# A change to a kernel

A Trainium2 kernel in raw Bass. Each change is traced through the code before it is run; then its result is given, and at the end why.

## The inputs

From the reference program:

~~~python
D_MODEL = 2048
BATCH = 1
SEQ = 256
DEPTH = 2
CTX_LEN = 256
GRID_W = 64
D_MIX = D_MODEL
HEAD_DIM = 128
ATTN_W = D_MIX // 2
N_HEADS = ATTN_W // HEAD_DIM
N_KV_HEADS = 2
GQA_GROUP = N_HEADS // N_KV_HEADS
KV_W = N_KV_HEADS * HEAD_DIM
POOL_W = D_MIX // 4
POOL_WINDOWS = (2, 4, 8, 16)
POOL_GROUPS = len(POOL_WINDOWS)
POOL_GC = POOL_W // POOL_GROUPS
FOURIER_W = D_MIX - ATTN_W - POOL_W
FOURIER_GROUPS = 4
FOURIER_GC = FOURIER_W // FOURIER_GROUPS
OFF_Q = 0
OFF_K = OFF_Q + ATTN_W
OFF_V = OFF_K + KV_W
OFF_POOL = OFF_V + KV_W
OFF_FOURIER = OFF_POOL + POOL_W
OFF_GATE = OFF_FOURIER + FOURIER_W
IN_W = OFF_GATE + D_MIX
Q_BLOCK = 128
ROPE_THETA = 10000.0
AXIS_ROT = HEAD_DIM // 2
EPS = 1e-6
CHUNK = 64
N_EVEN = (DEPTH + 1) // 2
N_ODD = DEPTH // 2
ROPE_THETA_2 = 500000.0
NORM_EPS = 1e-5
A_HEADS = 8
A_HEAD_DIM = 128
A_ROPE_DIM = A_HEAD_DIM // 4
A_NOPE_DIM = A_HEAD_DIM - A_ROPE_DIM
A_V_DIM = 128
A_WIDTH = A_HEADS * A_V_DIM
A_Q_RANK = 512
A_KV_RANK = 256
def setup_inputs(seed=0):
    out = dict(first_inputs(seed))
    for name, value in second_inputs(seed + 1).items():
        if name != "x":
            out[name + "_2"] = value
    return out
def setup_inputs(seed=0):
    import zlib
    import numpy as np
    out = dict(_drawn_inputs(seed))
    spreads = {}
    factors = {'ctx': 2.764,
     'ada_b': 3.637,
     'norm_g': 4.535,
     'q_norm_g': 8.0,
     'k_norm_g': 8.0,
     'pool_scale': 6.022,
     'norm_xattn_2': 8.0,
     'norm_mem_2': 8.0,
     'final_norm_2': 8.079,
     'dsa_cq_norm_2': 3.866,
     'dsa_ckv_norm_2': 8.0,
     'dsa_kidx_norm_2': 3.577,
     'rwkv_w2_2': 3.572,
     'rwkv_a0_2': 3.548,
     'rwkv_k_k_2': 8.0,
     'rwkv_k_a_2': 6.28,
     'rwkv_ln_w_2': 6.966,
     'rwkv_ln_b_2': 7.308,
     's5_lam_re_2': 64.0,
     's5_lam_im_2': 22.056,
     's5_log_dt_2': 25.08,
     's5_b_re_2': 30.808,
     's5_b_im_2': 31.312,
     's5_c_re_2': 30.896,
     's5_c_im_2': 30.944,
     's5_b_glu_2': 39.678,
     'norm_ffn_2': 4.637}
    for name, (base, spread) in spreads.items():
        noise = np.random.default_rng([zlib.crc32(name.encode()), seed]).standard_normal(out[name].shape)
        drawn = base * np.exp(spread * noise) if base else spread * noise
        out[name] = jnp.asarray(drawn.astype(out[name].dtype))
    for name, factor in factors.items():
        out[name] = (out[name] * factor).astype(out[name].dtype)
    return out
~~~

## The kernel

This version passes the check below. Parts that the changes do not touch are left out, as marked.

~~~python
import numpy as np
# ... lines 2 to 7 stand in the diff
ACT = mybir.ActivationFunctionType
ALU = mybir.AluOpType
AX = mybir.AxisListType
P = 128
RING = 3
# ... lines 13 to 15 left out
class Sig:
    def __init__(self, sem):
        self.sem, self.n, self.at = sem, 0, {}
    def up(self, key=None, by=1):
        self.n += by
        if key is not None:
            self.at[key] = self.n
        return self.sem, by
    def of(self, key):
        return self.sem, self.at.get(key, 1)
    def now(self):
        return self.sem, self.n
class Port:
    def __init__(self, do):
        self.do, self.met = do, {}
    def wait_ge(self, sem, value):
        if value > self.met.get(sem.name, 0):
            self.met[sem.name] = value
            self.do.wait_ge(sem, value)
# ... lines 35 to 40 left out
class Banks:
    def __init__(self, banks):
        self.banks, self.i, self.free = banks, 0, [None] * len(banks)
    def take(self, sig, key):
        j = self.i % len(self.banks)
        self.i += 1
        was, self.free[j] = self.free[j], (sig, key)
        return self.banks[j], (was[0].of(was[1]) if was else (sig.sem, 0))
    def part(self, a, b):
        p = Banks(self.banks[a:b])
        p.free = self.free[a:b]
        return p
def together(*steps):
    left = list(steps)
    while left:
        for g in list(left):
            if next(g, left) is left:
                left.remove(g)
def r3(ap, k):
    return ap.rearrange("p (k t) -> p k t", k=k)
class K:
    def __init__(self, nc, ctx, D, at, cat):
        self.D = D
        sem = lambda n: Sig(ctx.enter_context(nc.semaphore(n)))
        self.tile, self.prod = sem("tile_done"), sem("product_done")
        self.hi, self.lo, self.lo2 = sem("w_high"), sem("w_low"), sem("w_low_pool")
        self.act, self.dve, self.gps = sem("act_result"), sem("dve_result"), sem("pool_result")
# ... lines 68 to 75 stand in the diff
        self.nc = nc
        self.ring = self.place("ring", 0, RING * SLAB).rearrange("p (r n) -> p r n", r=RING)
        self.pcs = self.place("pieces", 12288, 4096 * NPC, FR)
# ... lines 79 to 92 left out
        self.sq = [self.scr[:, 1024:2048], self.scr[:, 3072:4096]]
# ... lines 94 to 96 left out
        self.at, self.cat = at, cat
        self.plan()
    def place(self, name, word, words, dt=F):
        return self.nc.alloc_sbuf_tensor_at(name, [P, words], dt, offset=self.base + 4 * word)[:, :]
    def col(self, n, i=None):
        a, w = self.at[n]
# ... lines 103 to 115 stand in the diff
    def plan(self):
        D = self.D
        self.slabs, self.piece, self.raw, self.first, self.out_by = [], [], {}, {}, []
# ... lines 119 to 146 left out
        for l in range(2):
            for s in (1, 0):
                wi = lambda a, b: [D["win"][l * 18 + i] for i in range(a, b)]
                full = l == 0 or s == 0
                if full:
                    gates(("gate", l, s), wi(10, 18), 3 if (l, s) == (0, 1) else 4)
                    for i in range(4):
                        gates(("pool" if i < 2 else "four", l, s, i % 2), wi(6 + i, 7 + i), 2 * (i % 2))
# ... lines 155 to 165 left out
        for l in range(2):
            if l:
                gemm("odin", [D["odin"][i] for i in range(8)])
# ... lines 169 to 202 left out
def sp_weights(K):
    sp = K.sp
    for i, (src, n) in enumerate(K.slabs):
# ... lines 206 to 221 left out
        sp.do.dma_start(K.ring[:, i % RING, 0:n], src).then_inc(*K.landed[i % RING].up(i, 16))
def weights_of(K, p):
    src, kt, nw, j, i = K.piece[p]
    ap, landed = K.slab_at(i)
    return ap.rearrange("p (k n) -> p k n", k=kt)[:, :, j * P:(j + 1) * P], kt, landed
def act_feed(K, to):
    a = K.a
    while K.fed["a"] < to:
        K.fed["a"] += 1
        p = K.fed["a"]
        w, kt, landed = weights_of(K, p)
        a.wait_ge(*landed)
# ... lines 234 to 239 left out
def dve_feed(K, to):
    v = K.v
    while K.fed["v"] < to:
        K.fed["v"] += 1
        p = K.fed["v"]
        w, kt, landed = weights_of(K, p)
        s = slice(0, min(kt, 8))
        v.wait_ge(*landed)
# ... lines 248 to 251 left out
        v.do.tensor_tensor(lo[:, s, :], w[:, s, :], hi[:, s, :].bitcast(F), ALU.subtract).then_inc(*K.lo.up(p))
def pool_feed(K, to):
    g = K.g
    while K.fed["g"] < to:
        K.fed["g"] += 1
        p = K.fed["g"]
        w, kt, landed = weights_of(K, p)
        if kt < 16:
            continue
        s = slice(8, 16)
        g.wait_ge(*landed)
        if p >= NPC:
            g.wait_ge(*K.tile.of(p - NPC))
        g.wait_ge(*K.hi.of((p, 1)))
        hi, lo = K.parts_of(p)
        g.do.tensor_tensor(lo[:, s, :], w[:, s, :], hi[:, s, :].bitcast(F), ALU.subtract).then_inc(*K.lo2.up(p))
def ahead(K, p):
    return p if p in K.stop or p + 1 == len(K.piece) else p + 1
def pe_tile(K, p, op, opkey, freed, side=None, every=4, order=None):
# ... lines 271 to 297 left out
def in_fours(a):
    return a.rearrange("p (k r) -> p k r", r=4)
# ... lines 300 to 319 left out
def dve_part(K, op, opkey, k, src):
    K.v.wait_ge(*K.act.of((*opkey, k)))
    K.v.do.tensor_tensor(part(op, 1, k, src), src, part(op, 0, k, src).bitcast(F), ALU.subtract).then_inc(*K.dve.up((*opkey, k)))
def pe_norm(K, key, kt):
    pe = K.pe
    b, was = K.xb.take(K.act, (*key, "std"))
    K.bank[key] = b
    pe.wait_ge(*was)
    for k in range(kt):
        pe.wait_ge(*(K.dve if k % 2 else K.act).of((*key, "sq", k)))
        t = pe.do.matmul(b[:, 0:256], K.ones, K.sq[k // 4 % 2][:, k % 4 * 256:k % 4 * 256 + 256], start=k == 0, stop=k == kt - 1)
        if k % 4 == 3 or k == kt - 1:
            t.then_inc(*K.prod.up((*key, "sq", k // 4)))
def act_norm_sum(K, key, src, kt, D, eps):
    a = K.a
    for k in range(0, kt, 2):
        if k >= 8:
            a.wait_ge(*K.prod.of((*key, "sq", k // 4 - 2)))
        a.do.activation(K.sq[k // 4 % 2][:, k % 4 * 256:k % 4 * 256 + 256], src(k), ACT.Square).then_inc(*K.act.up((*key, "sq", k)))
    a.wait_ge(*K.prod.of((*key, "sq", (kt - 1) // 4)))
    a.do.activation(K.rstd, K.bank[key][:, 0:256], ACT.Sqrt, bias=K.eps[eps], scale=1.0 / D).then_inc(*K.act.up((*key, "std")))
def dve_norm_sum(K, key, src, kt):
    v = K.v
    for k in range(1, kt, 2):
        if k >= 8:
            v.wait_ge(*K.prod.of((*key, "sq", k // 4 - 2)))
        v.do.tensor_tensor(K.sq[k // 4 % 2][:, k % 4 * 256:k % 4 * 256 + 256], src(k), src(k), ALU.mult).then_inc(*K.dve.up((*key, "sq", k)))
# ... lines 347 to 363 left out
def dve_shifted(K, op, opkey, k, y, shift):
    K.v.wait_ge(*K.act.of((*opkey, k)))
    K.v.do.scalar_tensor_tensor(out=half(op, 1, k), in0=y, scalar=shift(k), in1=half(op, 0, k).bitcast(F), op0=ALU.add,
                                op1=ALU.subtract).then_inc(*K.dve.up((*opkey, k)))
# ... lines 368 to 371 left out
        v.do.scalar_tensor_tensor(out=dst(k), in0=src(k), scalar=gain(k), in1=K.rstd, op0=ALU.mult,
                                  op1=ALU.mult).then_inc(*K.dve.up((*key, "y", k)))
def adder(K, key):
    return K.gps if key in (("nf", 0), ("nf", 1)) else K.dve
def act_square(K, key, k, src, z=0, gain=1.0):
# ... lines 377 to 379 left out
    a.do.activation(K.sqr[z][k % 2] if k else K.acc[z], src, ACT.Square, scale=gain).then_inc(*K.act.up((*key, "sq", k)))
def dve_square(K, key, k, z=0):
    v = K.v
    if k:
        v.wait_ge(*K.act.of((*key, "sq", k)))
# ... lines 385 to 387 left out
def pool_square(K, key, k):
    g = K.g
    g.wait_ge(*K.act.of((*key, "sq", k)))
    if k > 1:
        g.wait_ge(*K.gps.of((*key, "acc", k - 1)))
    g.do.tensor_tensor(K.acc[0], K.acc[0], K.sqr[0][k % 2], ALU.add).then_inc(*K.gps.up((*key, "acc", k)))
def pe_total(K, key, z=0):
    pe = K.pe
    b, was = K.xb.take(K.act, (*key, "std"))
    K.bank[key] = b
# ... lines 398 to 404 left out
def act_std(K, key, eps, dst):
    K.a.wait_ge(*K.prod.of((*key, "sum")))
    K.a.do.activation(dst, K.bank[key][:, 0:256], ACT.Sqrt, bias=K.eps[eps], scale=1.0 / 2048).then_inc(*K.act.up((*key, "std")))
def dve_rstd(K, key, dst):
    K.v.wait_ge(*K.act.of((*key, "std")))
    K.v.do.reciprocal(dst, dst).then_inc(*K.dve.up((*key, "rstd")))
def act_scaled(K, op, opkey, k, src, gain):
    K.a.do.activation(half(op, 0, k), src, ACT.Identity, scale=gain).then_inc(*K.act.up((*opkey, k)))
def dve_scaled(K, op, opkey, k, src, gain):
    K.v.wait_ge(*K.act.of((*opkey, k)))
    K.v.do.scalar_tensor_tensor(out=half(op, 1, k), in0=src, scalar=gain, in1=half(op, 0, k).bitcast(F), op0=ALU.mult,
                                op1=ALU.subtract).then_inc(*K.dve.up((*opkey, k)))
# ... lines 417 to 464 left out
def dve_max(K, h, n, qt, mask=None):
# ... lines 466 to 479 left out
def act_exp(K, h, n, qt, masked=False):
# ... lines 481 to 488 left out
    a.do.activation(h.p(n, qt), x, ACT.Exp, bias=st[:, 1:2], scale=SC, accum_out=st[:, 2:3]).then_inc(*K.act.up(h.key("ex", n, qt)))
# ... lines 490 to 499 left out
    K.X = r3(K.place("x1", K.low, 8192), 16)
    K.M = r3(K.place("m", o, 4096), 16)
    K.cst = K.place("const1", o + 4096, 1920)
    o += 4096 + 1920
    con = lambda n: K.cst[:, K.cat[n][0]:K.cat[n][0] + K.cat[n][1]]
    K.cos1, K.sin1, K.perm1, K.csc = con("cos1"), con("sin1"), con("perm1"), con("csc")
    K.cn, K.snneg = r3(con("cn"), 2), r3(con("snneg"), 2)
    ada = K.place("ada", o + 4736, 304)
    K.ada = [ada[:, 96 * i:96 * i + 96].rearrange("p (k s) -> p k s", s=2) for i in range(2)]
    K.sil = ada[:, 0:16]
    K.gsc = ada[:, 192:224].rearrange("p (k s) -> p k s", s=2)
    K.sc, K.sel = ada[:, 224:286], ada[:, 288:290]
    K.fgn = K.sil
    K.KT = r3(K.place("kt", o, 1024), 2)
    K.VT = K.place("vt", o + 1024, 1024).rearrange("p (t d) -> p t d", t=4)
    z = K.place("z", o + 2048, 1920)
    K.qb = [z[:, 256 * i:256 * i + 256] for i in range(3)]
    K.zb = [z[:, 640 * i:640 * i + 640] for i in range(3)]
    K.fw = K.place("fw", o + 3968, 512)
    K.r2 = K.place("r2", o + 4480, 256)
    scr = K.scr
    K.tq = scr[:, 0:256]
    K.tsq = [scr[:, 256:512], scr[:, 512:768]]
    K.row = scr[:, 768:1024]
    K.fb = [scr[:, 1024 + 256 * i:1280 + 256 * i] for i in range(4)]
    K.sg = [scr[:, 3072:3328], scr[:, 3328:3584]]
    K.ub = [scr[:, 2048 + 512 * i:2560 + 512 * i] for i in range(4)]
    K.vb = [scr[:, 1024:1280], scr[:, 1280:1536]]
# ... lines 528 to 533 left out
def act_start(K):
# ... lines 535 to 538 left out
    a.do.activation(K.sil, K.col("c"), ACT.Exp, scale=-1.0).then_inc(*K.act.up(("exp", 0)))
    a.wait_ge(*K.dve.of(("silu", 0)))
    a.do.activation(K.sil, K.col("c_ctx"), ACT.Exp, scale=-1.0).then_inc(*K.act.up(("exp", 1)))
# ... lines 542 to 566 left out
def pe_ada(K, l, c):
    pe, key = K.pe, ("ada", l, c)
    ap, landed = K.slab_at(K.raw[key])
    w = r3(ap, 16)
    b, was = K.xb.take(K.act, ("row", l, c))
    K.bank[key] = b
    pe.wait_ge(*landed)
# ... lines 574 to 593 left out
        K.turning = None
# ... lines 595 to 598 left out
        K.turning = K.fills[K.fill[p]]
# ... lines 600 to 658 left out
        v.do.scalar_tensor_tensor(out=K.M[:, k, :], in0=x_at(K, s)(k), scalar=K.gsc[:, k, s:s + 1], in1=K.rstd, op0=ALU.mult,
                                  op1=ALU.mult).then_inc(*K.dve.up(("n1", l, s, "y", k)))
# ... lines 661 to 844 left out
        v.do.scalar_tensor_tensor(out=m, in0=b, scalar=K.col(f"ps{l}", n), in1=m, op0=ALU.mult, op1=ALU.mult).then_inc(*K.dve.up(("pool3", *t)))
# ... lines 846 to 878 left out
    v.do.scalar_tensor_tensor(out=buf, in0=buf, scalar=gain, in1=K.r2, op0=ALU.mult, op1=ALU.mult).then_inc(*K.dve.up(("hnorm", *t, n)))
# ... lines 880 to 1143 left out
        K.turning = (0, c)
# ... lines 1145 to 1195 left out
    K.x = r3(K.place("x2", K.low, 4096), 16)
    K.mixw = K.place("mix", K.low + 4096, 4096)
    K.mix = r3(K.mixw, 16)
    o = K.rest
    K.opb = K.place("opb", o, 8192, FR)
    ev = K.place("even", o, 8960)
    K.R, K.KK, K.VV = (r3(ev[:, 2048 * i:2048 * i + 2048], 8) for i in range(3))
    K.LO = r3(ev[:, 6144:6912], 3)
    K.cq, K.ckv, K.kid, K.kro = r3(ev[:, 6912:7936], 4), r3(ev[:, 7936:8448], 2), ev[:, 8448:8704], ev[:, 8704:8960]
    K.spare = ev[:, 6912:8960]
    K.rr, K.omu = K.scr[:, 3072:3328], K.scr[:, 3328:3355]
    K.ht = [K.scr[:, 0:256], K.scr[:, 256:512]]
    q = 12288
    d = K.place("dsa", q + 8192, 7168)
    K.wk = d[:, 0:1024]
    K.ckvT = r3(d[:, 3072:3584], 2)
    K.q8, K.qi = r3(d[:, 1024:3072], 8), r3(d[:, 3584:5632], 8)
    K.SC, K.NEG = r3(d[:, 5632:6144], 2), r3(d[:, 6144:6656], 2)
    K.rot = [d[:, 6656 + 256 * i:6912 + 256 * i] for i in range(2)]
    dc, e = K.mixw[:, 2048:2820], K.scr
    K.dc, K.tab = dc, K.mixw[:, 2820:3844].rearrange("p (a b t) -> p a b t", a=2, b=2)
    K.permA, K.permI, K.inv, K.allow = dc[:, 0:P], dc[:, P:256], dc[:, 256:260], r3(dc[:, 260:772], 2)
    K.an, K.turns, K.iota = (e[:, 512 + 256 * i:768 + 256 * i] for i in range(3))
    K.sqd, K.rsd = [e[:, 1280 + 256 * i:1536 + 256 * i] for i in range(4)], [e[:, 2304 + 256 * i:2560 + 256 * i] for i in range(3)]
    K.sfi, K.wix = e[:, 3360:3362], r3(e[:, 3392:3424], 2)
    w = K.place("rwkv", q, 16384)
    i0 = K.piece[K.first["mixout", 0]][4]
    K.lent = {i0: ("kkn", 3), i0 + 1: ("oc", 3), i0 + 2: ("oc", 3)}
    lora, ra, rb = (K.ring[:, i % RING, :] for i in K.lent)
    eight = lambda a, k: r3(a[:, 512 * k:512 * k + 512], 8)
    K.lwA, K.aaA, K.kkA = ([eight(w, 4 * a + n) for n in range(4)] for a in range(3))
    K.by_chunk = [w[:, 2048 * a:2048 * a + 2048].rearrange("p (n i t) -> p i n t", n=4, i=8) for a in range(3)]
    K.L, K.Wi = w[:, 6144:6656], eight(w[:, 6656:7168], 0)
    K.Wp = w[:, 7168:7688].rearrange("p (i t) -> p i t", i=8)
    u = w[:, 8192:16384]
    K.LW = r3(lora[:, 0:3072], 3)
    K.A, K.RW = ([eight(u[:, a:a + 1024], d) for a in (7168, 0, 1024)] for d in range(2))
    K.BR, K.KA, K.KR = ([eight(u[:, a:a + 1536], d) for a in (2048, 5632)] for d in range(3))
    K.gg = [eight(u, 7 + n) for n in range(4)]
    K.gg_by = u[:, 3584:5632].rearrange("p (n i t) -> p i n t", n=4, i=8)
    K.VTc, K.BTc, K.KTc = ([eight(ra, 2 * a + d) for d in range(2)] for a in range(3))
    K.cmask = ra[:, 3584:4096]
    K.S, K.Ss, K.Rb, K.Ub = [eight(rb, d) for d in range(2)], eight(rb, 2), eight(rb, 3), eight(rb, 4)
    K.Pd, K.Qd, K.X0, K.X1, K.Tt, K.Px, K.oc, K.osq = (eight(K.scr, d) for d in range(8))
    K.rkb, K.T = ([eight(K.spare, 2 * d + a) for d in range(2)] for a in range(2))
    K.kksq = r3(w[:, 6144:8192], 8)
    K.rc = rc = K.place("rwkc", o + 8960, 1920)
    m = lambda d: rc[:, 64 * d:64 * d + 64]
    K.mU, K.mUi, K.u16, K.l16, K.l32, K.l64, K.i64 = (m(d) for d in range(7))
    K.b64, K.ind, K.spread = rc[:, 448:576], rc[:, 576:832].rearrange("p (i h) -> p i h", i=8), rc[0:32, 832:1856]
    st = K.place("rwks", o + 10880, 96)
    K.m8 = st[:, 64:96].rearrange("p (q n) -> p q n", q=2)
    K.osum, K.omean, K.ovar, K.onek = (st[:, 8 * d:8 * d + 8] for d in range(4))
    K.we = [st[:, 32 + 8 * d:40 + 8 * d] for d in range(3)]
# ... lines 1250 to 1345 left out
MAG = 12582912.0
# ... lines 1347 to 1410 left out
def dve_dsa_ahead(K, n):
    v, an, y, tab = K.v, K.an, K.turns, dsa_tables(K)
# ... lines 1413 to 1451 left out
    if n in (32, 33):
        key, buf, cos, sin = ((("rki",), K.kid, tab[2], tab[3]), (("rkr",), K.kro, tab[0], tab[1]))[n - 32]
# ... lines 1454 to 1476 left out
def pe_dsa_queries(K, name, n):
    pe = K.pe
    ap, landed = K.slab_at(K.raw[name])
# ... lines 1480 to 1503 left out
def pe_dsa(K):
# ... lines 1505 to 1530 left out
    ap, landed = K.slab_at(K.raw["ukuv"])
# ... lines 1532 to 1682 left out
def dve_select(K):
    v = K.v
    def of(qt):
        return K.SC[:, qt, :], K.m8[:, qt, :], *(K.scr[:, 1536 + 1024 * qt + 256 * i:1792 + 1024 * qt + 256 * i] for i in range(4))
    def at(key, qt):
# ... lines 1688 to 1862 left out
def act_prepare(K, n):
# ... lines 1864 to 1873 left out
    for i in range(8):
        a.do.activation(K.lwA[n][:, i, :], K.aaA[n][:, i, :], ACT.Identity, bias=K.onek[:, i:i + 1],
                        scale=K.col("k_a", i)).then_inc(*K.act.up(("ka", n)))
# ... lines 1877 to 1930 left out
def act_turned(K, n):
    a = K.a
    for name, dst in (("VT", K.VTc), (None, None), ("BT", K.BTc), ("KT", K.KTc)):
        yield
        if name:
            a.wait_ge(*K.prod.of(("p" + name, n)))
            a.do.activation(dst[n % 2], bank8(K, ("p" + name, n)), ACT.Copy).then_inc(*K.act.up((name, n)))
# ... lines 1938 to 1953 left out
def pe_inverse(K, n):
    pe, a = K.pe, n % 3
    T = K.T[n % 2]
# ... lines 1957 to 1974 left out
    pe.wait_ge(*K.dve.of(("T", n, 0)))
    b = pe_bank(K, K.bi, ("P2T", n), (K.dve, ("T", n, 1)))
    pe_by_head(K, b, K.Qd, T).then_inc(*K.prod.up(("P2T", n)))
# ... lines 1978 to 1986 left out
    pe.wait_ge(*K.dve.of(("T", n, 1)))
    b = pe_bank(K, K.bi, ("P4T", n), (K.dve, ("T", n, 2)))
    pe_by_head(K, b, K.Qd, T).then_inc(*K.prod.up(("P4T", n)))
    yield
    pe.wait_ge(*K.act.of(("Qd", n, 3)))
    pe.wait_ge(*K.dve.of(("T", n, 2)))
    b = pe_bank(K, K.bi, ("P8T", n), (K.dve, ("T", n, 3)))
    pe_by_head(K, b, K.Qd, T).then_inc(*K.prod.up(("P8T", n)))
    yield
    for j, X in enumerate((K.X0, K.X1)):
        pe.wait_ge(*K.dve.of(("T", n, 3 + j)))
        b = pe_bank(K, K.bi, ("pTt", n, j), (K.act, ("Tt", n, j)))
        pe_by_head(K, b, T, K.i64).then_inc(*K.prod.up(("pTt", n, j)))
        b = pe_bank(K, K.bi, ("pPx", n, j), (K.act, ("Px", n, j)))
        pe_by_head(K, b, X, T).then_inc(*K.prod.up(("pPx", n, j)))
# ... lines 2002 to 2006 left out
def act_inverse(K, n):
# ... lines 2008 to 2010 left out
    a.wait_ge(*K.dve.of(("T", n, 0)))
# ... lines 2012 to 2029 left out
def dve_inverse(K, n):
    v, T = K.v, K.T[n % 2]
# ... lines 2032 to 2036 left out
    v.do.tensor_tensor(T, K.Pd, each(K.i64), ALU.add).then_inc(*K.dve.up(("T", n, 0)))
# ... lines 2038 to 2042 left out
    for name, dst, m in (("KA", K.KA, K.mU), ("KR", K.KR, K.mUi)):
        v.wait_ge(*K.prod.of((name, n)))
        v.do.tensor_tensor(dst[n % 2], bank8(K, (name, n)), each(m), ALU.mult).then_inc(*K.dve.up((name, n)))
    yield
    for lev, name in enumerate(("P2T", "P4T", "P8T")):
        v.wait_ge(*K.prod.of((name, n)))
        v.do.tensor_tensor(T, bank8(K, (name, n)), T, ALU.add).then_inc(*K.dve.up(("T", n, 1 + lev)))
        yield
    for j in range(2):
        yield
        v.wait_ge(*K.prod.of(("Tn", n, j)))
        v.do.tensor_tensor(T, bank8(K, ("Tn", n, j)), T, ALU.add).then_inc(*K.dve.up(("T", n, 4 + j)))
# ... lines 2055 to 2061 left out
def pe_chunk(K, n):
# ... lines 2063 to 2072 left out
    pe.wait_ge(*K.dve.of(("T", n, 5)))
    pe.wait_ge(*K.act.of(("Rb", n)))
    pe_by_head(K, b, K.T[d], K.Rb).then_inc(*K.prod.up(("pUb", n)))
# ... lines 2076 to 2090 left out
def act_chunk(K, n):
    a = K.a
    for name, dst in (("Rb", K.Rb), ("Ub", K.Ub)):
        a.wait_ge(*K.prod.of(("p" + name, n)))
        a.do.activation(dst, bank8(K, ("p" + name, n)), ACT.Copy).then_inc(*K.act.up((name, n)))
# ... lines 2096 to 2118 left out
def act_finish(K, n):
# ... lines 2120 to 2126 left out
    a.do.activation(K.ovar, K.ovar, ACT.Sqrt, bias=K.eps[64e-5], scale=1.0 / 64).then_inc(*K.act.up(("oroot", n)))
    yield
def dve_finish(K, n):
# ... lines 2130 to 2135 left out
    v.do.tensor_tensor(oc, bank8(K, ("po", n)), along(K.omean), ALU.subtract).then_inc(*K.dve.up(("oc", n)))
# ... lines 2137 to 2219 left out
def act_mixout(K, l):
# ... lines 2221 to 2227 left out
    for n in range(17):
# ... lines 2229 to 2232 left out
        if 6 <= n < 14:
            a.wait_ge(*K.load["mem"].of(("mem", l)))
# ... lines 2235 to 2250 left out
def pool_mem(K, l):
    g = K.g
    g.wait_ge(*K.dve.of(("mx", l, 15)))
    g.do.dma_start(K.mem, r3(K.D["mem"], 16)).then_inc(*K.load["mem"].up(("mem", l), 16))
# ... lines 2255 to 2419 left out
def act_next(K, l, k):
# ... lines 2421 to 2426 left out
    K.a.do.activation(K.mix[:, k, :], xb(K, k), ACT.Identity, scale=K.col("final_norm", k)).then_inc(*K.act.up(("nl", "g", k)))
# ... lines 2428 to 2473 left out
def act_s5_columns(K):
# ... lines 2475 to 2480 left out
    a.wait_ge(*K.dve.of("ph"))
    a.do.activation(ex, x, ACT.Exp).then_inc(*K.act.up())
    a.do.activation(em, x, ACT.Tanh, scale=0.5).then_inc(*K.act.up())
    a.do.activation(K.lim5, th, ACT.Sin).then_inc(*K.act.up())
    a.do.activation(sh, th, ACT.Sin, scale=0.5).then_inc(*K.act.up("sh"))
    for _ in range(4):
        yield
    a.wait_ge(*K.prod.of("lamT"))
    a.do.activation(K.lamT, K.bank["lamT"][0:64, 0:256], ACT.Copy).then_inc(*K.act.up("lamT"))
def dve_s5_columns(K):
    v = K.v
    dt, lr, x, th, ex, ph2, sh, d1, r, em, r2 = K.t5c
    ph, r4, lre, lim, fr, fi = K.ph5, K.r45, K.lre5, K.lim5, K.fr5, K.fi5
# ... lines 2494 to 2508 left out
    ts(ph, th, 1 / float(2 * np.pi), MAG, ALU.mult, ALU.add)
    ts(ph, ph, -MAG, None, ALU.add)
    for cc in (C1, C2, C3):
        v.wait_ge(*K.dve.now())
        v.do.scalar_tensor_tensor(out=th, in0=ph, scalar=-cc, in1=th, op0=ALU.mult, op1=ALU.add).then_inc(*K.dve.up())
    yield
    ts(th, th, 3.1415925, -3.1415925, ALU.min, ALU.max)
    ts(ph, th, 1 / float(2 * np.pi), None, ALU.mult, key="ph")
# ... lines 2517 to 2547 left out
    tt(fi, lim, lr, ALU.mult)
    tt(x, d1, li, ALU.mult)
# ... lines 2550 to 2555 stand in the diff
    dst, src = table_at(K, j), table_at(K, j + 1)
    g = 64 if which == "c" else 16
    if j == 0:
        v.wait_ge(*K.load["s5c"].of("s5c"))
        v.wait_ge(*K.load["lamT"].of("lamT"))
        v.wait_ge(*K.dve.of("fi"))
    if which == "c":
        over = lambda a: a[:, :, None].broadcast_to([P, 64, 16])
        a, b = (over(K.lre5), over(K.lim5)) if j else (over(K.fr5), over(K.fi5))
    else:
        a, b = (r3(K.row5[c], g) for c in range(2))
        v.wait_ge(*K.load["row5"].of("row5"))
# ... lines 2568 to 2574 stand in the diff
    T = r3(K.cross5, g // 2)
    for c in range(2):
        v.do.tensor_tensor(dst[c], src[c], a, ALU.mult).then_inc(*K.dve.up())
        yield
# ... lines 2579 to 2592 stand in the diff
        if u >= 2:
            a.wait_ge(*K.kept[u % 2].of(("kept", u - 2)))
        to = K.pad5[u % 2]
        for q in range(2):
# ... lines 2597 to 2602 left out
            a.do.activation(o, i, ACT.Copy, scale=K.half5[which == "b"][:, q:q + 1]).then_inc(*K.act.up(("pad", u)))
# ... lines 2604 to 2607 left out
def pe_s5_rows(K):
    pe = K.pe
    b, was = K.xb.take(K.act, "lamT")
    K.bank["lamT"] = b
# ... lines 2612 to 2615 left out
    t.then_inc(*K.prod.up("lamT"))
def pool_s5_rows(K):
    g = K.g
    g.wait_ge(*K.act.of("lamT"))
    g.do.dma_start(K.D["s5lam"], K.lamT).then_inc(*K.load["lamT"].up("lamT", 16))
def pool_s5_rows_back(K):
    g = K.g
    g.wait_ge(*K.load["lamT"].of("lamT"))
    g.wait_ge(*K.tile.of(K.first["up", 0, 0]))
    for c in range(2):
        for r in range(4):
            for q in range(2):
                at = 32 * r + 16 * q
                rows = K.D["s5lam"].rearrange("(m r) (c q t) -> r c q m t", r=4, c=2, q=2)[r, c, q]
                g.do.dma_start(K.row5[c][at:at + 16, :].rearrange("p (m t) -> p m t", m=16),
                               rows[None].broadcast_to([16, 16, 64])).then_inc(*K.load["row5"].up("row5", 16))
def act_s5_beside(K):
    yield from beside(*(delayed(pads_from(j), act_s5_pads(K, j)) for j in range(7)))
def dve_s5_beside(K):
    yield from beside(*(delayed(first_slot(j), dve_s5_table(K, j)) for j in range(7)))
def delayed(turns, steps):
    for _ in range(turns):
        yield
    yield from steps
def beside(*steps):
    left = list(steps)
    while left:
        for g in list(left):
            if next(g, left) is left:
                left.remove(g)
        yield
def pool_s5_store(K, u):
    g = K.g
    g.wait_ge(*K.act.of(("pad", u)))
    g.do.dma_start(stored_at(K, u), K.pad5[u % 2]).then_inc(*K.kept[u % 2].up(("kept", u), 16))
# ... lines 2651 to 2656 stand in the diff
        if t in store:
            pool_s5_store(K, store[t])
# ... lines 2659 to 2665 stand in the diff
    g.do.dma_start(K.T5[0], K.D["s5cc"]).then_inc(*K.load["s5c"].up("s5c", 16))
    g.do.dma_start(K.io5, K.D["dsac"][:, 0:256]).then_inc(*K.load["io5"].up("io5", 16))
def kept_all(K, e):
    for u in (26, 27):
        e.wait_ge(*K.kept[u % 2].of(("kept", u)))
def load_c(K, e, s):
    e.do.dma_start(K.TC[s % 2], K.D["s5tc"][s]).then_inc(*K.load["tc%d" % (s % 2)].up(("tc", s), 16))
LOADED_B = ["tb0", "tb1", "tb2", "tb1"]
# ... lines 2674 to 2676 left out
    e.do.dma_start(to[:, 1024:4096], K.D["s5tb"][s]).then_inc(*K.load[LOADED_B[s]].up(("tb", s), 16))
def load_k(K, e, s):
    e.do.dma_start(K.TC[0], K.D["s5tc"][s]).then_inc(*K.load["kc"].up(("kc", s), 16))
# ... lines 2680 to 2706 stand in the diff
    kept_all(K, sp)
    sp.wait_ge(*K.tile.of(p + 14))
    load_b(K, sp, 1)
# ... lines 2710 to 2720 left out
def pe_odin(K):
    for n in range(16):
        side = None if n else pe_totals(K, ("nm", 1))
# ... lines 2724 to 2730 stand in the diff
    pe = K.pe
    b, was = K.xb.take(K.act, ("K", s))
    K.bank["K", s] = b
    pe.wait_ge(*was)
    pe.wait_ge(*K.load["kc"].of(("kc", s)))
# ... lines 2736 to 2744 left out
def act_odin(K):
    a, p = K.a, K.first["odin"]
    for n in range(16):
# ... lines 2748 to 2750 left out
        if n in ORDER_K:
            s = ORDER_K[n]
            a.wait_ge(*K.load["bt%d" % (s % 2)].of(("bt", s)))
            a.do.activation(K.BT5[s % 2][:, 512:1024], K.BT5[s % 2][:, 512:1024], ACT.Copy, scale=-1.0).then_inc(*K.act.up(("bt", s)))
        if n - 1 in ORDER_K:
# ... lines 2756 to 2763 stand in the diff
        dve_feed(K, ahead(K, p + n))
        if n == 0:
            dve_rstd(K, ("nm", 1), K.rstd)
            v.wait_ge(*K.dve.now())
        dve_normed_by_fours(K, p + n, K.U[:, n, :], K.rstd, ("us", n)).then_inc(*K.dve.up(("u", n)))
        for _ in range(min(n - 12, 2)):
            next(steps)
# ... lines 2771 to 2804 stand in the diff
        a.wait_ge(*K.dve.of(("w", n - 3)))
    a.do.activation(r3(rt, 4)[:, :, 1:64], of_step(K.r45, n)[:, 0, :, None].broadcast_to([P, 4, 63]), ACT.Copy).then_inc(*K.act.up())
    a.wait_ge(*K.act.now())
# ... lines 2808 to 2815 stand in the diff
            pe_s5_in(K, s + 2)
        pe_s5_out(K, s, 1)
def pe_s5_in(K, s):
    pe = K.pe
    pe.wait_ge(*K.load[LOADED_B[s]].of(("tb", s)))
    pe.wait_ge(*K.dve.of(("u", 4 * s + 3)))
    bs = [pe_bank(K, K.z5b, ("z5", 4 * s + q), (K.dve, ("m1", 4 * s + q))) for q in range(4)]
    B = K.TB[s % 2].rearrange("p (k m c t) -> p k m c t", k=4, m=4, c=2)
    for r in range(4):
        for m in range(4):
            for c in range(2):
                for q in range(4):
                    q0 = 32 * q
                    t = pe.do.matmul(bs[q][:, 256 * c + 64 * m:256 * c + 64 * m + 64], B[q0:q0 + 32, 3 - r, m, c, :],
                                     K.U[q0:q0 + 32, 4 * s + m, 64 * r:64 * r + 64], start=r + m + c == 0, stop=r + m + c == 7)
    t.then_inc(*K.prod.up(("z5", 4 * s + 3)))
def pe_s5_out(K, s, h):
    pe = K.pe
    b = pe_bank(K, K.y5b, ("y5", s, h), (K.dve, ("u5", 4 * s + 2 * h + 1)))
# ... lines 2835 to 2838 left out
    pe.wait_ge(*K.gps.of(("p", 4 * s + 3)))
# ... lines 2840 to 2856 left out
                                     K.p5[4 * s % 8 + q][:, 256 * z + 64 * m:256 * z + 64 * m + 63], start=False, stop=r == 2 and z == 3)
    t.then_inc(*K.prod.up(("y5", 4 * s + 2 * h + 1)))
def act_s5(K):
# ... lines 2860 to 2865 stand in the diff
def slab_split(K, e, p):
    e.wait_ge(*K.hi.of((p, 1)))
    e.wait_ge(*K.lo.of(p))
    e.wait_ge(*K.lo2.of(p))
def dve_s5(K):
    v = K.v
    for n in range(17):
        if n < 16:
            c, b, M = K.cs5[n % 3], K.bank["z5", n][:, 0:512], K.m5[n % 2]
            v.wait_ge(*K.prod.of(("z5", n // 4 * 4 + 3)))
            v.wait_ge(*K.act.of(("tab", n)))
# ... lines 2877 to 2880 left out
        if 0 <= m < 16:
            wv, rt, M = K.wv5[m % 2], K.rt5[m % 3], K.m5[m % 2]
            v.wait_ge(*K.dve.of(("zz", m)))
            if m >= 2:
                v.wait_ge(*K.gps.of(("p", m - 2)))
            for o in range(2):
                v.do.tensor_tensor_scan(wv[:, 256 * o:256 * o + 256], rt, M[:, 512 * o:512 * o + 256], 0.0, ALU.mult, ALU.add).then_inc(*K.dve.up(("w", m)))
        if n < 16:
            M = K.m5[n % 2].rearrange("p (o h t) -> p o h t", o=2, h=2)
            v.wait_ge(*K.dve.of(("m1", n)))
            v.do.tensor_tensor(M[:, :, 0], M[:, :, 0], M[:, :, 1], ALU.subtract).then_inc(*K.dve.up(("zz", n)))
        if 0 <= m < 16:
            v.wait_ge(*K.dve.of(("w", m)))
            if m == 0:
                slab_split(K, v, K.first["odin"] + 15)
# ... lines 2896 to 2912 left out
                              op0=ALU.mult, op1=ALU.add).then_inc(*K.dve.up(("u5", i)))
def pool_s5(K):
# ... lines 2915 to 2922 stand in the diff
        g.do.tensor_tensor(K.p5[n % 8][:, 512:1024], K.wv5[n % 2], K.cs5[n % 3][:, 256:768], ALU.mult).then_inc(*K.gps.up(("p", n)))
def pe_glu(K):
# ... lines 2925 to 2954 left out
def dve_last(K):
# ... lines 2956 to 2959 left out
    for i in range(4):
        s = slice(4 * i, 4 * i + 4)
        v.do.tensor_tensor(K.mix[:, s, :], K.mix[:, s, :], K.rstd[:, None, :].broadcast_to([P, 4, 256]),
# ... lines 2963 to 3043 left out
def host_consts():
# ... lines 3045 to 3051 left out
    sin = np.zeros((P, 256), np.float32)
# ... lines 3053 to 3088 left out
def host_arrays(inp):
# ... lines 3090 to 3103 left out
    at, n = {}, 0
# ... lines 3105 to 3166 left out
def host_arrays2(inp, o, cols):
# ... lines 3168 to 3183 left out
    o["sf"] = np.broadcast_to(g["start_frame"].astype(np.int32).reshape(1, 1), (P, 1)).copy()
# ... lines 3185 to 3206 left out
    o["mem"] = np.ascontiguousarray(g["mem"][0].T.reshape(16, P, 256).transpose(1, 0, 2)).reshape(P, 4096)
    o["odin"] = pack(g["odd_w_in"][0], 16, 256)
# ... lines 3209 to 3211 left out
    T = np.zeros((2, 64, 4, 2, 16, 2, 16), np.float32)
    bc, cc = np.zeros((4, 2, 16, 2, 16, 64), np.float32), np.zeros((2, 64, 2, 64, 16), np.float32)
    for c, (bn, cn) in enumerate((("s5_b_re", "s5_c_re"), ("s5_b_im", "s5_c_im"))):
# ... lines 3215 to 3217 left out
        for q in range(2):
            B[:, q, :, :, c, q, :] = bc[:, q, :, c]
            T[q, :, :, c, :, q, :] = b[:, :, q].transpose(2, 0, 1, 3).reshape(64, 4, 16, 16)
    o["s5b"] = np.ascontiguousarray(B.reshape(P, 4, 1024).transpose(1, 0, 2))
    o["s5bt"] = np.ascontiguousarray(T.reshape(P, 4, 1024).transpose(1, 0, 2))
    o["s5bc"], o["s5cc"] = bc.reshape(P, 2048), cc.reshape(P, 2048)
def kernel(**inputs):
    import numpy as _np
    import concourse.bacc as _bacc
    from concourse.bass_utils import run_bass_kernel_spmd as _run
    nc = _bacc.Bacc("TRN2", target_bir_lowering=False, num_devices=1)
    arrays, at, cat = host_arrays({n: _np.asarray(v) for n, v in inputs.items()})
# ... lines 3230 to 3235 stand in the diff
    program(nc, D, out, at, cat)
    r = _run(nc, [{"in_" + n: a for n, a in arrays.items()}], core_ids=[0])
    y = r.results[0]["out_0"]
    return y.transpose(2, 1, 0).reshape(1, 256, 2048)
~~~

## The check

Each version is built for the chip and then run in the instruction-level simulator with its race detector on. The run must end, and the outputs must be finite and agree with the reference within bounds. A version can fail by a data race, a semaphore race, a deadlock, NaN or inf, wrong values, a read of memory that it has not written, or a refusal by the build. The simulator fills memory that was never written with NaN and refuses most reads of bytes that still belong to an earlier tile. The race detector takes semaphore waits and drains, with what follows from them, as order. Queue order serves between TensorE's matmuls and transposes, except in the row-tile case below; on another engine it does not order a compute instruction's write after an earlier compute instruction's read, whatever the distance. It also counts as data races, when nothing orders them, two engines on one PSUM bank and 32-partition quadrant, reads included; two matmuls from different row tiles of one tiling mode into one bank and quadrant; and two Pool instructions in which different Q7 cores both read or both write the same 16 partitions, the cores being counted from each operand's start partition. A wait on an engine's compute instruction covers its earlier compute instructions. Most reads of SBUF or PSUM bytes last written under another tensor's name are refused, padding included.

## Change 1, to the kernel above

~~~diff
--- before.py
+++ after.py
@@ -2,6 +2,7 @@
 import concourse.bass as bass
 from concourse import mybir
 from contextlib import ExitStack
+from itertools import chain
 F = mybir.dt.float32
 FR = mybir.dt.float32r
 I32 = mybir.dt.int32
@@ -68,8 +69,9 @@
         self.landed = [sem(f"slab{i}_landed") for i in range(RING)]
         self.load = {n: sem("in_" + n) for n in ("cols", "io", "const1", "xin", "xctx", "auxa0", "auxa1", "auxa2", "auxb0",
                                                  "auxb1", "auxb2", "fw", "dsac", "sf", "rwkc", "rwkc2", "lora", "s5b", "s5c",
-                                                 "io5", "mem", "kc", "lamT", "row5", "bt0", "bt1", "tc0", "tc1", "tb0", "tb1", "tb2")}
+                                                 "io5", "mem", "kc", "lamT", "row5", "bt0", "bt1", "tc0", "tc1", "tb0", "tb1", "tb2", "an0", "an1")}
         self.kept = [sem(f"table{i}_stored") for i in range(2)]
+        self.turned = sem("angles_stored")
         self.stored = sem("out_stored")
         self.ps = [ctx.enter_context(nc.psum_tensor(f"ps{i}", [P, 512], F)) for i in range(8)]
         self.base = (nc.sbuf_base + 31) // 32 * 32
@@ -103,13 +105,12 @@
         return self.cols[:, a + (i or 0):a + (w if i is None else i + 1)]
     def begin(self, dry):
         for s in [self.tile, self.prod, self.hi, self.lo, self.lo2, self.act, self.dve, self.gps, self.stored,
-                  *self.landed, *self.kept, *self.load.values()]:
+                  *self.landed, *self.kept, self.turned, *self.load.values()]:
             s.n = 0
         nc = self.nc
         self.pe, self.a, self.v, self.g, self.sp = (
             Port(Count() if dry else e) for e in (nc.tensor, nc.scalar, nc.vector, nc.gpsimd, nc.sync))
         self.tb, self.xb, self.wide = Banks(self.ps[0:3]), Banks(self.ps[3:7]), Banks(self.ps)
-        self.z5b, self.y5b = Banks([self.ps[i] for i in (3, 4, 5, 6, 7, 0)]), Banks(self.ps[1:3])
         self.bank = {}
         self.turning = None
         self.fed = {"a": -1, "v": -1, "g": -1}
@@ -2550,6 +2551,36 @@
     yield
     tt(fi, fi, x, ALU.subtract)
     tt(fi, fi, ph2, ALU.mult, "fi")
+T_AFTER_ANGLES = {(2, 1, 0): 7, (4, 0, 1): 15}
+T_BEFORE_ANGLES = {0: (2, 0, 1), 8: (4, 0, 0)}
+def pool_s5_angle(K, n):
+    g = K.g
+    aq, at = K.cross5[:, 0:256], K.cross5[:, 256:512]
+    if n == 0:
+        g.wait_ge(*K.load["io5"].of("io5"))
+        g.wait_ge(*K.dve.of("ph"))
+    else:
+        g.wait_ge(*K.turned.of(("angle5", n - 1)))
+    if n in T_BEFORE_ANGLES:
+        g.wait_ge(*K.dve.of(("table", *T_BEFORE_ANGLES[n])))
+    four = in_fours(K.io5)[:, :, 0][:, None, :].broadcast_to([P, 4, 64])
+    turn = of_step(K.ph5, n)[:, 0, :, None].broadcast_to([P, 4, 64])
+    g.do.tensor_tensor(r3(aq, 4), four, turn, ALU.mult).then_inc(*K.gps.up())
+    g.wait_ge(*K.gps.now())
+    g.do.tensor_scalar(at, aq, 1.0, MAG, ALU.mult, ALU.add).then_inc(*K.gps.up())
+    yield
+    g.wait_ge(*K.gps.now())
+    g.do.tensor_scalar(at, at, -MAG, None, ALU.add).then_inc(*K.gps.up())
+    g.wait_ge(*K.gps.now())
+    g.do.tensor_tensor(aq, aq, at, ALU.subtract).then_inc(*K.gps.up())
+    g.wait_ge(*K.gps.now())
+    g.do.dma_start(K.D["s5an"][n // 2][:, 256 * (n % 2):256 * (n % 2) + 256], aq).then_inc(*K.turned.up(("angle5", n), 16))
+    yield
+def act_s5_angle(K, m):
+    a = K.a
+    if m >= 2:
+        a.wait_ge(*K.act.of(("sin", 2 * m - 3)))
+    a.do.dma_start(K.an5[m % 2], K.D["s5an"][m]).then_inc(*K.load["an%d" % (m % 2)].up(("an", m), 16))
 def dve_s5_table(K, j):
     v = K.v
     which, k = TABLES[j]
@@ -2568,7 +2599,7 @@
     if j == 4:
         v.wait_ge(*K.load["s5b"].of("s5b"))
     if j:
-        v.wait_ge(*K.dve.of(("table", j - 1)))
+        v.wait_ge(*K.dve.of(("table", j - 1, 1, 1)))
     if j >= 2:
         v.wait_ge(*K.act.of(("pad", 4 * j - 5)))
     dst, src = ([r3(t[:, c, :], g) for c in range(2)] for t in (dst, src))
@@ -2579,14 +2610,16 @@
         for h in range(2):
             s = slice(g // 2 * h, g // 2 * h + g // 2)
             v.wait_ge(*K.dve.now())
+            if (j, c, h) in T_AFTER_ANGLES:
+                v.wait_ge(*K.turned.of(("angle5", T_AFTER_ANGLES[j, c, h])))
             v.do.tensor_tensor(T, src[1 - c][:, s], b[:, s], ALU.mult).then_inc(*K.dve.up())
             v.wait_ge(*K.dve.now())
-            v.do.tensor_tensor(dst[c][:, s], dst[c][:, s], T, ALU.add if c else ALU.subtract).then_inc(*K.dve.up(("table", j)))
+            v.do.tensor_tensor(dst[c][:, s], dst[c][:, s], T, ALU.add if c else ALU.subtract).then_inc(*K.dve.up(("table", j, c, h)))
             yield
 def act_s5_pads(K, j):
     a = K.a
     which, k = TABLES[j]
-    a.wait_ge(*K.dve.of(("table", j)))
+    a.wait_ge(*K.dve.of(("table", j, 1, 1)))
     a.wait_ge(*K.dve.of("half5"))
     for u in range(4 * j, 4 * j + 4):
         s = u % 4
@@ -2651,6 +2684,7 @@
 def pool_s5_beside(K):
     g, p = K.g, K.first["up", 0, 0]
     store = {pads_from(u // 4) + u % 4 * (1 + (u >= 24)) + 2 + (u >= 24): u for u in range(28)}
+    angles = chain.from_iterable(pool_s5_angle(K, n) for n in range(16))
     for t in range(2, 128):
         if t == 4:
             pool_s5_rows_back(K)
@@ -2659,7 +2693,12 @@
         if t == pads_from(3) + 5:
             g.wait_ge(*K.act.of(("pad", 15)))
             g.do.dma_start(K.T5[0], K.D["s5bc"]).then_inc(*K.load["s5b"].up("s5b", 16))
+        if t == 112:
+            kept_all(K, g)
+            load_k(K, g, 2)
         pool_feed(K, p + t)
+        if t // 16 in (2, 4):
+            next(angles)
 def pool_s5_first(K):
     g = K.g
     g.wait_ge(*K.dve.of(("nmem", 0, "h", 15)))
@@ -2680,27 +2719,23 @@
     e.do.dma_start(K.BT5[s % 2], K.D["s5bt"][s]).then_inc(*K.load["bt%d" % (s % 2)].up(("bt", s), 16))
 def pool_odin(K):
     g, p = K.g, K.first["odin"]
-    kept_all(K, g)
-    load_k(K, g, 2)
     pool_feed(K, p)
     g.wait_ge(*K.tile.of(p - 1))
     load_b(K, g, 0)
     pool_feed(K, p + 2)
     g.wait_ge(*K.prod.of(("K", 2)))
     load_k(K, g, 3)
-    pool_feed(K, p + 5)
+    pool_feed(K, p + 4)
     g.wait_ge(*K.prod.of(("K", 3)))
     load_k(K, g, 1)
-    pool_feed(K, p + 8)
+    pool_feed(K, p + 7)
     g.wait_ge(*K.prod.of(("K", 1)))
     load_k(K, g, 0)
     pool_feed(K, p + 11)
-    pool_s5_angle(K, 0)
     pool_feed(K, p + 13)
     slab_split(K, g, p + 13)
     for rt in K.rt5:
         g.do.memset(r3(rt, 4)[:, :, 0:1], 0.0).then_inc(*K.gps.up("zeros"))
-    pool_s5_angle(K, 1)
     pool_feed(K, p + 15)
 def sp_s5_tables(K):
     sp, p = K.sp, K.first["odin"]
@@ -2724,7 +2759,10 @@
         pe_tile(K, K.first["odin"] + n, K.opa, ("nm", 1, "h"), (K.dve, ("us", n)), side, 6)
         if n in ORDER_K:
             pe_s5_direct(K, ORDER_K[n])
-        if n == 11:
+        if n == 12:
+            at = K.ps.index(K.bank["tile", K.first["odin"] + 10])
+            K.z5b = Banks([K.ps[i] for i in (3, 4, 5, 6, 7, at)])
+            K.y5b = Banks([K.ps[i] for i in range(3) if i != at])
             K.pe.wait_ge(*K.act.of(("K", 0)))
             pe_s5_in(K, 0)
 def pe_s5_direct(K, s):
@@ -2756,8 +2794,15 @@
             s = ORDER_K[n - 1]
             a.wait_ge(*K.prod.of(("K", s)))
             a.do.activation(K.K5[:, 384 * s:384 * s + 384], K.bank["K", s][:, 0:384], ACT.Copy).then_inc(*K.act.up(("K", s)))
+        if n == 10:
+            a.wait_ge(*K.prod.of(("K", 0)))
+            a.wait_ge(*K.turned.of(("angle5", 15)))
+            act_s5_angle(K, 0)
+            act_s5_angle(K, 1)
         if n >= 13:
             act_s5_tables(K, n - 13)
+        if n == 14:
+            act_s5_angle(K, 2)
 def dve_odin(K):
     v, p, steps = K.v, K.first["odin"], dve_s5(K)
     for n in range(16):
@@ -2771,34 +2816,16 @@
     drain(steps)
 def of_step(a, n, d=1):
     return a.rearrange("p (m q) -> p q m", q=4)[:, n % 4:n % 4 + d, n // 4 * 4:n // 4 * 4 + 4]
-def pool_s5_angle(K, m):
-    g = K.g
-    if m == 0:
-        g.wait_ge(*K.prod.of(("K", 0)))
-        g.wait_ge(*K.load["io5"].of("io5"))
-    else:
-        g.wait_ge(*K.gps.of(("angle5", m - 1)))
-    four = in_fours(K.io5)[:, :, 0][:, None, None, :].broadcast_to([P, 2, 4, 64])
-    turn = of_step(K.ph5, 2 * m, 2)[:, :, :, None].broadcast_to([P, 2, 4, 64])
-    g.do.tensor_tensor(K.aq.rearrange("p (d m k) -> p d m k", d=2, m=4), four, turn, ALU.mult).then_inc(*K.gps.up())
-    g.wait_ge(*K.gps.now())
-    g.do.tensor_scalar(K.at5, K.aq, 1.0, MAG, ALU.mult, ALU.add).then_inc(*K.gps.up())
-    g.wait_ge(*K.gps.now())
-    g.do.tensor_scalar(K.at5, K.at5, -MAG, None, ALU.add).then_inc(*K.gps.up())
-    g.wait_ge(*K.gps.now())
-    if m >= 2:
-        g.wait_ge(*K.act.of(("tab", 2 * m - 3)))
-    g.do.tensor_tensor(K.an5[m % 2], K.aq, K.at5, ALU.subtract).then_inc(*K.gps.up(("angle5", m)))
 def act_s5_tables(K, n):
     a, an, sq, c, rt = K.a, K.an5[n // 2 % 2][:, 256 * (n % 2):256 * (n % 2) + 256], K.sq5[n % 2], K.cs5[n % 3], K.rt5[n % 3]
-    a.wait_ge(*K.gps.of(("angle5", n // 2)))
+    a.wait_ge(*K.load["an%d" % (n // 2 % 2)].of(("an", n // 2)))
     if n < 3:
         a.wait_ge(*K.gps.of("zeros"))
     else:
         a.wait_ge(*K.dve.of(("p", n - 3)))
         a.wait_ge(*K.gps.of(("p", n - 3)))
     a.do.activation(c[:, 256:512], an, ACT.Sin, scale=-6.283185).then_inc(*K.act.up())
-    a.do.activation(sq, an, ACT.Sin, scale=3.1415925).then_inc(*K.act.up())
+    a.do.activation(sq, an, ACT.Sin, scale=3.1415925).then_inc(*K.act.up(("sin", n)))
     a.wait_ge(*K.act.now())
     a.do.activation(sq, sq, ACT.Square).then_inc(*K.act.up())
     if n >= 3:
@@ -2808,8 +2835,9 @@
     a.do.activation(c[:, 0:256], sq, ACT.Copy, scale=-2.0, bias=1.0).then_inc(*K.act.up())
     a.do.activation(c[:, 512:768], sq, ACT.Copy, scale=2.0, bias=-1.0).then_inc(*K.act.up(("tab", n)))
 def pe_s5(K):
+    K.pe.wait_ge(*K.dve.of(("u", 13)))
+    pe_s5_in(K, 1)
     K.pe.wait_ge(*K.dve.of(("u", 15)))
-    pe_s5_in(K, 1)
     for s in range(4):
         pe_s5_out(K, s, 0)
         if s < 2:
@@ -2860,6 +2888,8 @@
     a = K.a
     for n in range(3, 16):
         act_s5_tables(K, n)
+        if n % 2 and n < 13:
+            act_s5_angle(K, n // 2 + 2)
     for i in range(16):
         a.wait_ge(*K.dve.of(("u5", i)))
         a.do.activation(K.U[:, i, :], K.U[:, i, :], ACT.Gelu_apprx_tanh).then_inc(*K.act.up(("gelu", i)))
@@ -2915,8 +2945,6 @@
     g = K.g
     slab_split(K, g, K.first["odin"] + 15)
     for n in range(16):
-        if n % 2 and (n + 3) // 2 < 8:
-            pool_s5_angle(K, (n + 3) // 2)
         g.wait_ge(*K.dve.of(("w", n)))
         if n >= 8:
             g.wait_ge(*K.prod.of(("y5", n // 4 * 4 - 5)))
@@ -3230,6 +3258,7 @@
     D = {n: nc.dram_tensor("in_" + n, a.shape, mybir.dt.from_np(a.dtype), kind="ExternalInput").ap()
          for n, a in arrays.items()}
     D["s5tc"] = nc.dram_tensor("s5_c_tables", (4, P, 4096), F, kind="Internal").ap()
+    D["s5an"] = nc.dram_tensor("s5_angles", (8, P, 512), F, kind="Internal").ap()
     D["s5lam"] = nc.dram_tensor("s5_lambda", (64, 256), F, kind="Internal").ap()
     D["s5tb"] = nc.dram_tensor("s5_b_tables", (4, P, 3072), F, kind="Internal").ap()
     out = nc.dram_tensor("out_0", (P, 16, 256), F, kind="ExternalOutput").ap()
~~~

### Trace

1. The diff in order.
 - The `chain` import; new load semaphores `an0`, `an1`; a new semaphore `turned`, reset in `begin`.
 - `z5b`/`y5b` move from `begin` to `pe_odin`.
 - A new per-step `pool_s5_angle` computes in `cross5` and stores to DRAM `s5an`; `act_s5_angle` loads `an5[m % 2]`.
 - The table key becomes `("table", j, c, h)`, with a wait on `turned` before some writes of `T`.
 - `pool_s5_beside` runs the angles at t = 32..47 and 64..79, and `load_k(K, g, 2)` at t = 112.
 - `pool_odin` feeds p+4 and p+7 where it fed p+5 and p+8.
 - `pe_s5_in(K, 0)` moves to n == 12; `pe_s5_in(K, 1)` now waits for `("u", 13)`.
 - ACT issues the angle loads at n = 10 and 14 and inside `act_s5`; the old angle calls go from Pool.
 - DRAM `s5an` is added, (8, 128, 512).

2. Generator count. Each angle has two yields, so 16 angles give 32 yields. `t // 16 in (2, 4)` gives 16 + 16 = 32 calls. Call 1 runs angle 0 to its first yield, call 2 issues its DMA, and call 32 issues angle 15's DMA. No call meets an exhausted generator. Angles 0..7 are stored by t = 47, and 8..15 by t = 79.

3. Scratch. `T = r3(K.cross5, g // 2)` covers 512 words (32 × 16, or 8 × 64). `aq` is words 0..255 and `at` is words 256..511, so both fit and both collide with `T`. Can DVE and Pool meet there?
 - Angle 0 waits for `("table", 2, 0, 1)`, the subtract that last read `T`. The next writer, (2,1,0), waits for `turned` of angle 7.
 - Angle 8 waits for (4,0,0); the next writer, (4,0,1), waits for angle 15.
 - A middle case, (3,0,0), lies between angles 7 and 8, and angle 8 starts only after (4,0,0).
 Both windows are fenced on both sides.

4. Within an angle each dependent Pool instruction waits for `gps.now()`. Angle n waits for `turned` at 16n before it overwrites `aq`, so the preceding DMA has finished reading. Only one such DMA is in flight, so no two share a pending wait on the semaphore. The Trainium skill (DMA page) asks for the full 16 before the data counts as landed; angle 15 is awaited at 256, after every earlier multiple.

5. Shapes. `in_fours(K.io5)[:, :, 0]` is [128, 64], broadcast to [128, 4, 64]. `of_step(K.ph5, n)[:, 0, :, None]` is [128, 4, 1], broadcast alike. The product is 256 words. Half n % 2 of row n // 2 in `s5an` matches the reader's `an5[n // 2 % 2][:, 256 * (n % 2):...]`. The arithmetic matches the old code, and every operand is SBUF on Pool. `io5` has its load wait and `ph5` the `"ph"` wait.

6. Can DVE block Pool by waiting for `turned` too early? DVE's slots come from `first_slot`, whose lines are left out, as are the lines that call the steps. One table takes six turns. Tables 0, 1, 2 from turn 0 put (2,0,1) at turn 14 and (2,1,0) at turn 16, a boundary of 16. If turns run in alternate blocks of 16 tiles, Pool's windows at t = 32..47 and 64..79 fall between them. The printed numbers fit this, but the dry slots are unseen. No cycle follows from the printed lines.

7. `load_k(K, g, 2)` at t = 112 first calls `kept_all`, which needs stores 26 and 27. Store 27 is issued by Pool itself at `pads_from(6) + 9`, so this hangs only if that slot exceeds 112. `pads_from` is left out. The stores do end inside `range(2, 128)`. With 48 turns in three blocks the tables end near t = 95, which puts the last store near 105. As to `TC[0]`, the old load came after `pool_feed(p + 127)`, which proves only about tile 125. The last block's operand was then still being read, so that operand cannot lie there. The placement line itself is left out.

8. Pool feeds. Pool waits for `prod` of K3 after feeding p+4, and of K1 after p+7. A cycle would need K3 after tile 5 or K1 after tile 8. `ORDER_K` is left out; positions such as 1, 4, 7, 10 satisfy old and new feeds alike. Nothing printed contradicts them.

9. ACT at n = 10 waits for `("K", 0)`. If K0 follows tile 10, is a cycle formed? ACT has by then fed what tile 10 needs, since its weights are fed ahead. Pool issues `load_k(K, g, 0)` after K1 and feeds p+11 without needing ACT's later turns. The evacuation of K0 at ACT's n = 11 precedes PE's wait at n = 12. No cycle is found.

10. The `an5` buffers. m = 0 and 1 load after `prod` of K0, the wait the old angle 0 had. Old angle 1 also came after `slab_split(K, g, p + 13)`, which `an5[1]` no longer has. Its placement is left out; the split stands directly before the `rt5` memset, so its evident purpose is `rt5`. Reuse: m = 2 waits for `("sin", 1)`, after both reads of `an5[0]`. In `act_s5`, n = 3 loads m = 3 after sin 3, and n = 11 loads m = 7 after sin 11. All eight rows are loaded once, and `an0`/`an1` have one pending DMA each.

11. PSUM. `tb` rotates three banks, so tile 13 takes tile 10's bank, `at`. At n = 12 the fresh `z5b` is 3, 4, 5, 6, 7, `at`. `pe_s5_in(K, 0)` takes 3..6 after ACT's K0 evacuation. `pe_s5_in(K, 1)` takes 7, `at`, 3, 4. Bank `at` was last read by DVE for tile 13, and `K.pe.wait_ge(*K.dve.of(("u", 13)))` covers that. Banks 3 and 4 carry the `("m1", ...)` waits from `take`. `y5b` holds the banks of tiles 14 and 15, and the `("u", 15)` wait precedes `pe_s5_out`. The early start is sound, and U columns 4..7 are covered by u 13.

12. First DVE step at n = 13: it needs z5 3, issued after tile 12, and `tab` 0, issued by ACT at n = 13 after Pool's zeros. Zeros need the splits of p+13, fed by n = 12 on ACT and DVE. Nothing here waits for tile 14.

13. Removed Pool waits. In `pool_s5`, `("w", n)` still follows DVE's wait for `tab` n, so the reads of `cs5` stay ordered. The renamed table keys are changed at the printed users: the next table, the pads and the angles. `turned` is reset in `begin` like the others.

14. Weighing. The riskiest new access is the angle scratch in `cross5`, closed by `T_BEFORE_ANGLES` and `T_AFTER_ANGLES`; next is bank `at`, closed by u 13. What remains open rests on slot functions and placements that are left out: a hang from slots, or a race on `an5[1]` or `TC[0]`. The printed constants agree with one another, so a pass is the forecast.

Verdict before the run: it passes the check (chance of passing: 76 in 100).

### Result

The version passed the check. It also gave the right result on a Trainium2 chip.

## Why change 1 passed

A near version deadlocked:

~~~text
DeadlockException: Deadlock detected!
simulate(): machine quiescent with 13 timeline(s) still parked — deadlock:
  Core 0: ACT waits for an instruction of its own.
  Core 0: ACT is stuck at I-29013 (DMACopy, kernel.py:2583): act_result (Sem105) is 1157 and must be >= 1159. ACT I-29016 (Activation, kernel.py:2827) would add 1, but comes 2 instructions after this wait, on the same engine; 361 more instructions would add to it.
  Core 0: PE is stuck at I-17864 (EventSemaphore, just before kernel.py:2874): dve_result (Sem106) is 2247 and must be >= 2259. DVE I-35577 (TensorTensor, kernel.py:2907) would add 1, but DVE is stuck at it; 769 more instructions would add to it.
  Core 0: SP is stuck
~~~

From that version to this one:

~~~diff
--- before.py
+++ after.py
@@ -2888,7 +2888,7 @@
     a = K.a
     for n in range(3, 16):
+        act_s5_tables(K, n)
         if n % 2 and n < 13:
             act_s5_angle(K, n // 2 + 2)
-        act_s5_tables(K, n)
     for i in range(16):
         a.wait_ge(*K.dve.of(("u5", i)))
~~~

The easiest place to break is the order inside ACT's own loop in `act_s5`. `act_s5_angle(K, m)` refills `an5[m % 2]` only after `a.wait_ge(*K.act.of(("sin", 2 * m - 3)))`. At n = 3 the call has m = 3, so it needs `("sin", 3)`, which only `act_s5_tables(K, 3)` signals, on the same engine.

Here `act_s5_tables(K, n)` comes first, so every odd n from 3 to 11 waits for a Sin already issued. The near version put the load first. Its message says ACT waits for an instruction of its own: `act_result` is 1157 and must reach 1159. The two missing increments are the two Sin activations of that table: the one on `c[:, 256:512]` gives 1158, and the one on `sq`, keyed `("sin", n)`, gives 1159. The named Activation, I-29016, is likely the first of them. PE and DVE are stuck too, likely behind the missing tables.

The deciding rule comes from the code and the message: an in-order queue cannot pass a wait that only a later instruction of that queue meets. The load must stay ordered behind the two Sin activations, because it overwrites angles that they read. The call at n == 14 has the same shape: m = 2 needs `("sin", 1)`, and `act_s5_tables(K, 1)` precedes it.

The trace in hindsight. The forecast was right. Step 10 decided it: it checked that m = 2 follows sin 1, m = 3 follows sin 3 and m = 7 follows sin 11. The near version reversed that order for the loads in `act_s5`, m = 3 to 7. 

Steps 6, 7, 8 and 9 rested on left-out slot functions, `NPC` or `ORDER_K`. Step 7's "near 105" was a guess, since `pads_from` is not printed; that the stores end inside `range(2, 128)` follows from the pass of the version before, which issues them in the same loop. Step 11 took the use of `tb` by `pe_tile` as given.

The passing run settles for the simulator the open doubts about a hang from slots and a race on `an5[1]` or `TC[0]`.

To carry over. When a refill is moved onto the queue of the engine that also consumes the buffer, check for each trip that the increment its wait names is issued earlier on that queue, by resolving the key's index for the first and last trip.
